# A change to a kernel

A Trainium2 kernel in raw Bass. Each change is traced through the code before it is run; then its result is given, and at the end why.

## The inputs

From the reference program:

~~~python
D_MODEL = 1024
BATCH = 1
SEQ = 512
DEPTH = 2
GRID_W = 64
GLA_HEADS = 4
GLA_DK = 64
GLA_DV = 128
GLA_RANK = 16
GLA_TAU = 16.0
GLA_CHUNK = 64
NA_HEADS = 8
NA_DH = 64
WIN_H = 8
WIN_W = 16
Q_BLOCK_W = 16
K_BLOCK_W = 32
N_EXPERTS = 32
N_GROUPS = 4
EXPERTS_PER_GROUP = N_EXPERTS // N_GROUPS
TOP_K = 2
D_EXPERT = 512
MOE_BLOCK = 128
GLA_QK_W = GLA_HEADS * GLA_DK
GLA_V_W = GLA_HEADS * GLA_DV
NA_W = NA_HEADS * NA_DH
MIX_W = GLA_V_W + NA_W
IN_W = 2 * GLA_QK_W + 2 * GLA_V_W + 2 * GLA_RANK + 3 * NA_W
EPS = 1e-6
NEG = -1e30
kernel_name = "hybrid_gla_natten_grouped_moe_encoder"
_drawn_inputs = setup_inputs
def setup_inputs(seed: int = 0) -> dict:
    key = jax.random.key(seed)
    ks = jax.random.split(key, 20)
    nrm = lambda k, s: jax.random.normal(k, s, jnp.float32)
    D = D_MODEL
    return {
        "x": nrm(ks[0], (BATCH, SEQ, D)),
        "c": nrm(ks[1], (BATCH, D)),
        "w_ada": nrm(ks[2], (DEPTH, D, 6 * D)) * (0.5 * D ** -0.5),
        "b_ada": nrm(ks[3], (DEPTH, 6 * D)) * 0.02,
        "attn_norm": 1.0 + 0.05 * nrm(ks[4], (DEPTH, D)),
        "ffn_norm": 1.0 + 0.05 * nrm(ks[5], (DEPTH, D)),
        "w_in": nrm(ks[6], (DEPTH, D, IN_W)) * D ** -0.5,
        "gla_gate_w": nrm(ks[7], (DEPTH, 2, GLA_RANK, GLA_QK_W)) * GLA_RANK ** -0.5,
        "gla_gate_b": 0.1 * nrm(ks[8], (DEPTH, 2, GLA_QK_W)),
        "gla_out_norm": 1.0 + 0.05 * nrm(ks[9], (DEPTH, GLA_DV)),
        "na_q_norm": 1.0 + 0.05 * nrm(ks[10], (DEPTH, NA_DH)),
        "na_k_norm": 1.0 + 0.05 * nrm(ks[11], (DEPTH, NA_DH)),
        "na_rpb": 0.02 * nrm(ks[12], (DEPTH, NA_HEADS, 2 * WIN_H - 1, 2 * WIN_W - 1)),
        "w_out": nrm(ks[13], (DEPTH, MIX_W, D)) * MIX_W ** -0.5,
        "router_w": nrm(ks[14], (D, N_EXPERTS)) * D ** -0.5,
        "router_b": 0.01 * nrm(ks[15], (N_EXPERTS,)),
        "w1": nrm(ks[16], (DEPTH, N_EXPERTS, D, D_EXPERT)) * D ** -0.5,
        "w3": nrm(ks[17], (DEPTH, N_EXPERTS, D, D_EXPERT)) * D ** -0.5,
        "w2": nrm(ks[18], (DEPTH, N_EXPERTS, D_EXPERT, D)) * D_EXPERT ** -0.5,
    }
def setup_inputs(seed=0):
    import zlib
    import numpy as np
    out = dict(_drawn_inputs(seed))
    spreads = {}
    factors = {'na_q_norm': 8.0, 'na_k_norm': 4.388, 'na_rpb': 8.0}
    for name, (base, spread) in spreads.items():
        noise = np.random.default_rng([zlib.crc32(name.encode()), seed]).standard_normal(out[name].shape)
        drawn = base * np.exp(spread * noise) if base else spread * noise
        out[name] = __import__('jax').numpy.asarray(drawn.astype(out[name].dtype))
    for name, factor in factors.items():
        out[name] = (out[name] * factor).astype(out[name].dtype)
    return out
~~~

## The kernel

This version passes the check below. Parts that the changes do not touch are left out, as marked.

~~~python
from contextlib import ExitStack
import concourse.bass as bass
from concourse import mybir
F32 = mybir.dt.float32
I32 = mybir.dt.int32
ALU = mybir.AluOpType
ACT = mybir.ActivationFunctionType
AX = mybir.AxisListType.X
P = 128
T = 512
D = 1024
L = 2
KD = D // P
TT = T // P
ROWS, COLS = 8, 64
# ... lines 16 to 23 left out
NEG = -1e30
TAU_INV = 1.0 / 16.0
# ... lines 26 to 28 left out
RPB_PAD = 16
KEY_AT = [0, 1, 3, 4]
RPB_OFF = [0, -8, -8, -16]
MASK_OF = [0, 1, 1, 2]
# ... lines 33 to 45 left out
    def at(self, l, n):
        assert self.first + n > 0
        return l * self.per + self.first + n
def tile_plan():
    t = [(("x", 1, tt, h), "ad"[h]) for tt in range(TT) for h in range(2)]
    t += [(("q", d), "a") for d in range(2)] + [(("ada", 0), "d"), (("ada", 0, 1), "d")]
    t += [(("k", d), "a") for d in range(2)] + [(("ada", 1), "d"), (("lf",), "a")]
    t += [(("v", 0, c), "a") for c in range(3)] + [(("ada", 2), "d"), (("v", 0, 3), "a")]
# ... lines 54 to 59 left out
    t += [(("ada", 3), "d"), (("ada", 3, 1), "d")] + [(("g", h), "a") for h in range(2)]
    t += [(("U", s), "d") for s in range(TT - 1)]
    t += [(("P", 7, c), "a") for c in range(TT)] + [(("g", h), "a") for h in range(2, 4)]
    fill = [[("kn", 0)], [("kn", 1)], [("kn", 2)], [("kn", 3)], [("vf", 0)],
            [("vf", 1), ("vt", 0, 0), ("vt", 0, 1)],
            [("ada", 4), ("vf", 2), ("vt", 1, 0), ("vt", 1, 1), ("vf", 3), ("vt", 2, 0), ("vt", 2, 1), ("vt", 3, 0),
             ("vt", 3, 1)]]
    who = {"kn": "d", "ada": "d", "kms": "a", "vf": "a", "vt": "a"}
    for n, lev in enumerate(LEVELS):
        for c in range(TT):
            t += [(("P", lev, c), "d")]
            t += [(("kms", n - 1), "a")] if c == 1 and 1 <= n <= 4 else []
        t += [(k, who[k[0]]) for k in fill[n]]
    for pre in ("qn", "o"):
# ... lines 74 to 85 stand in the diff
        elif kind == "x":
            t += [(("x", 2, at[0], h), "ad"[h]) for h in range(2)]
        else:
            t += [((kind, *at), "d")]
    t += [(("rank",), "d"), (("over",), "d"), (("slot",), "d"), (("slot2",), "d"), (("experts",), "d")]
    return t
def build(nc, A):
    plan = tile_plan()
    index = {key: n for n, (key, _) in enumerate(plan)}
    taken, seen = {}, {"a": 0, "d": 0}
    side = {("kn", i): 6 + i % 2 for i in range(4)}
# ... lines 97 to 99 left out
    mean_of = {"kn": "kms", "qn": "qms", "o": "oms"}
    def taken_at(key):
        if key[0] in mean_of:
            return index[(mean_of[key[0]], key[1])] + 0.5
        if key[0] == "S" and key[1] % 2 and key[2] == 0:
            return index[("S", key[1] - 1, 1)] + 0.5
        return index[key]
    order = sorted(plan, key=lambda e: taken_at(e[0]))
    for key, who in order:
        seen[who] += 1
        taken[key] = (who, seen[who])
    with ExitStack() as ctx:
        def sb(name, shape, dt=F32):
            return ctx.enter_context(nc.sbuf_tensor(name, shape, dt))
# ... lines 114 to 124 left out
        ident = sb("ident", [P, P])
# ... lines 126 to 129 left out
        after = sb("after", [P, P])
        before = sb("before", [P, P])
# ... lines 132 to 144 left out
        mx = sb("mx", [P, 2, 4])
        nmx = sb("nmx", [P, 2, 4])
        sm = sb("sm", [P, 2, 4])
        rsm = sb("rsm", [P, 2, 4])
# ... lines 149 to 183 left out
        qn = flat[:, 8192:8192 + 2048].rearrange("p (d t) -> p d t", d=4)
# ... lines 185 to 195 left out
        bm = [bm_early[:, h, :, :] for h in range(4)] + [bm_late[:, u, :, :] for u in range(2)]
        v_tm = z(2048).rearrange("p (c n) -> p c n", c=TT)
        sg = z(2048).rearrange("p (h n) -> p h n", h=4)
        assert Z == 6 * 4096
        cat = hT
# ... lines 201 to 205 left out
        P_sb = pool_a[:, 0:4096].rearrange("p (u c n) -> p u c n", u=4, c=4)
        PT_sb = pool_a[:, 4096:6144].rearrange("p (u c n) -> p u c n", u=2, c=4)
# ... lines 208 to 214 left out
        kn = pool_b[:, 0:2048].rearrange("p (d t) -> p d t", d=4)
        vn = pool_b[:, 2048:5632].rearrange("p (n f) -> p n f", n=7)
# ... lines 217 to 247 left out
        bank = [ctx.enter_context(nc.psum_tensor(f"bank{i}", [P, 512], F32)) for i in range(8)]
# ... lines 249 to 251 left out
        tile_ready = sig("tile_ready", len(plan))
        act_took = sig("act_took", seen["a"])
        dve_took = sig("dve_took", seen["d"])
# ... lines 255 to 285 left out
        cat_g = sig("cat_g", 1)
        bm_done = sig("bm_done", 8)
        smax_done, sexp_done = sig("smax_done", 8), sig("sexp_done", 8)
        prob_done = sig("prob_done", 8)
        on_done = sig("on_done", 4)
        cat_n = sig("cat_n", 4)
# ... lines 292 to 321 left out
        def pass_on(eng):
            eng.sem_inc(passed[id(eng)].s, 1)
# ... lines 324 to 328 left out
        def free_bank(pe, l, key):
            held = held_before(key)
            if held is not None:
                who, count = taken[held]
                took = act_took if who == "a" else dve_took
                pe.wait_ge(took.s, took.at(l, count))
            return bank_of(key)
# ... lines 336 to 340 left out
        def ap_of(v, off, dims):
            return bass.AP(tensor=v.tensor, offset=v.offset + off, ap=[v.ap[0]] + dims)
# ... lines 343 to 359 left out
        def _(sp):
# ... lines 361 to 376 left out
            for l in range(L):
# ... lines 378 to 382 left out
                def ada(m):
# ... lines 384 to 409 left out
                sp.wait_ge(tile_ready.s, tile_ready.at(l, index[("qn", 3)] + 1))
# ... lines 411 to 480 left out
        def _(pe):
            def mm(out, lhsT, rhs, start, stop):
                return nc.tensor.matmul(out, lhsT, rhs, start=start, stop=stop, skip_group_check=True)
# ... lines 484 to 501 left out
            for l in range(L):
                def norm_transposes(which, tt):
# ... lines 504 to 507 left out
                    for h in range(2):
                        out = free_bank(pe, l, ("x", which, tt, h))
                        for k in range(4):
                            rows = xn[0][tt] if which == 1 else x_sb[:, tt, :]
                            src = rows.rearrange("p (n k) -> p k n", k=KD)[:, 4 * h + k, :]
                            last = nc.tensor.transpose(out[:, k * P:(k + 1) * P], src, ident[:, :])
                        last.then_inc(tile_ready.s, 1)
                def hT_ready(which, tt):
                    pe.wait_ge(act_took.s, act_took.at(l, taken[("x", which, tt, 0)][1]))
                    pe.wait_ge(dve_took.s, dve_took.at(l, taken[("x", which, tt, 1)][1]))
# ... lines 518 to 520 left out
                def feature_tile(key, w, col):
# ... lines 522 to 524 left out
                    last.then_inc(tile_ready.s, 1)
                def token_tile(key, w, tokens):
# ... lines 527 to 529 left out
                    last.then_inc(tile_ready.s, 1)
                def ada_tile(n):
                    out = free_bank(pe, l, ("ada", n))
                    pe.wait_ge(ada_used.s, ada_used.at(l, 4 * (n + 1)))
                    if n in (0, 3):
                        mm(out[:, :], ones[:, :], acc[:, 0:512], True, True).then_inc(tile_ready.s, 1)
                        out = free_bank(pe, l, ("ada", n, 1))
                        mm(out[:, :], ones[:, :], acc[:, 512:1024], True, True).then_inc(tile_ready.s, 1)
                    else:
                        sum_chunk(out).then_inc(tile_ready.s, 1)
# ... lines 540 to 556 left out
                last.then_inc(tile_ready.s, 1)
# ... lines 558 to 563 left out
                pe.wait_ge(act_took.s, act_took.at(l, taken[("lf",)][1]))
                pe.wait_ge(gatew_in.s, gatew_in.at(l, 112))
                for c in range(TT):
                    out = free_bank(pe, l, ("z", c))
                    mm(out[:, :], lfx[:, c * P:(c + 1) * P], gatew[:, :], True, True).then_inc(tile_ready.s, 1)
# ... lines 569 to 572 left out
                for r in range(2):
                    for d in range(2):
# ... lines 575 to 578 left out
                        last.then_inc(tile_ready.s, 1)
                for c in range(2, 4):
                    token_tile(("v", 1, c), w, lambda k: hT[:, k, c * P:(c + 1) * P])
                for c in range(TT):
                    out = free_bank(pe, l, ("kx", c))
                    mm(out[:, 0:256], after[:, :], la[:, c, 0:256], True, True)
                    mm(out[:, 256:512], before[:, :], la[:, c, 256:512], True, True).then_inc(tile_ready.s, 1)
# ... lines 586 to 589 left out
                    last.then_inc(tile_ready.s, 1)
# ... lines 591 to 594 left out
                for s in range(TT - 1):
# ... lines 596 to 601 left out
                    last.then_inc(tile_ready.s, 1)
                def mean_tile(key, n, weights):
                    out = free_bank(pe, l, key)
                    pe.wait_ge(sq_done.s, sq_done.at(l, n + 1))
                    mm(out[:, :], weights[:, :], sq[:, n % 2, :], True, True).then_inc(tile_ready.s, 1)
                def level_tiles(lev, kv, qv, mean_of=None):
                    for m in range(2):
                        outs = [free_bank(pe, l, ("P", lev, 2 * m + half)) for half in range(2)]
                        for n in range(4):
                            at = (n % 2) * T + (2 * m + n // 2) * P
                            for half in range(2):
                                rows = slice(64 * half, 64 * half + 64)
                                last = mm(outs[half][:, n * P:(n + 1) * P], kv[rows, at:at + P], qv[rows, at:at + P],
                                          True, True)
                                if n == 3:
                                    last.then_inc(tile_ready.s, 1)
# ... lines 618 to 623 left out
                for n, lev in enumerate(LEVELS):
# ... lines 625 to 628 left out
                    while done < len(plan) and plan[done][0][0] in FILLERS:
                        key = plan[done][0]
                        if key[0] == "kn":
                            feature_tile(key, piece(6 + key[1] // 2), (key[1] % 2) * P)
                        elif key[0] == "ada":
# ... lines 634 to 636 left out
                        else:
                            out = free_bank(pe, l, key)
                            pe.wait_ge(act_took.s, act_took.at(l, taken[("vf", key[1])][1]))
                            for n7 in range(4 * key[2], min(4 * key[2] + 4, 7)):
                                last = nc.tensor.transpose(out[:, (n7 % 4) * P:(n7 % 4 + 1) * P],
                                                           ekx[:, key[1] % 2, n7 * 64:n7 * 64 + P], ident[:, :])
                            last.then_inc(tile_ready.s, 1)
                        done += 1
                for i, ms in ((0, None), (1, 0), (2, 1), (3, 2), (None, 3)):
                    if i is not None:
                        feature_tile(("qn", i), piece(10 + i // 2), (i % 2) * P)
# ... lines 648 to 653 stand in the diff
                    if i is not None:
                        out = free_bank(pe, l, ("o", i))
                        for c in range(TT):
                            o = out[:, c * P:(c + 1) * P]
                            mm(o, v_tm[:, c, i * P:(i + 1) * P], amat[:, c, i, :], True, False)
                            last = mm(o, st[:, c, i * P:(i + 1) * P], qd[:, i, c * P:(c + 1) * P], False, True)
# ... lines 660 to 702 stand in the diff
                def ranks(half):
                    out = bank_of(("rank",))
                    pe.wait_ge(mask_done.s, mask_done.at(l, half + 1))
                    at = 64 * half
                    mm(out[:, at:at + 64], before[:, :], mask[:, at:at + 64], half == 0, half == 1)
                    mm(out[:, at + 32:at + 64], ones[:, :], mask[:, at:at + 32], False, True)
                    if half == 0:
                        mm(out[:, 64:128], ones[:, :], R["first"][:, 0:64], False, False)
                    for tt in (2 * half, 2 * half + 1):
                        last = mm(out[0:NE, 160:161], mask[:, tt * NE:(tt + 1) * NE], ones[:, 0:1], False, tt == TT - 1)
                    return last
                for kind, *at in TAIL:
                    if kind == "y":
                        for m in range(at[1], at[2]):
                            pe.wait_ge(wo_in[m].s, wo_in[m].at(l, 16))
                            token_tile(("y", m, at[0]), wo_w[m], lambda k: cat[:, k, at[0] * P:(at[0] + 1) * P])
                    elif kind == "cv":
                        out = free_bank(pe, l, ("cv",))
                        pe.wait_ge(cv_in.s, cv_in.at(l, 1))
                        mm(out[:, 0:NE], ones[:, :], rwB_sum, True, True).then_inc(tile_ready.s, 1)
# ... lines 723 to 726 left out
                    else:
# ... lines 728 to 732 left out
                        last.then_inc(tile_ready.s, 1)
                ranks(1).then_inc(tile_ready.s, 1)
# ... lines 735 to 738 left out
                mm(out[:, NE:NE + 1], nov, ones[0:NE, 0:1], True, True).then_inc(tile_ready.s, 1)
# ... lines 740 to 743 left out
                last.then_inc(tile_ready.s, 1)
# ... lines 745 to 747 left out
                last.then_inc(tile_ready.s, 1)
# ... lines 749 to 752 left out
                mm(out[:, 0:NBLK], expert_of[0:64, :], ident[0:64, 0:NBLK], True, True).then_inc(tile_ready.s, 1)
                def turn(u, t, rnd):
# ... lines 755 to 757 left out
                    for k in range(KD):
                        src = xg[:, u, :].rearrange("p (n k) -> p k n", k=KD)[:, k, :]
# ... lines 760 to 773 left out
                def turn_g(t):
                    pe.wait_ge(blk["g_done"].s, turns(t))
                    pe.wait_ge(blk["gTs_done"].s, turns(t, 1))
                    for q in range(2):
                        src = sil[:, 256:512].rearrange("p (n q) -> p q n", q=2)[:, q, :]
# ... lines 779 to 813 left out
        def _(act):
# ... lines 815 to 819 left out
            F = nc.scalar.activation
# ... lines 821 to 824 left out
            F(ctmp[:, :], c_sb[:, :], ACT.Exp, scale=-1.0).then_inc(c_act.s, 1)
# ... lines 826 to 840 left out
            for l in range(L):
# ... lines 842 to 850 left out
                def tile(key):
                    return ready(act, l, key)
                def shift(tt):
                    b = tile(("x", 1, tt, 0))
                    for k in range(4):
                        last = F(hT[:, k, tt * P:(tt + 1) * P], b[:, k * P:(k + 1) * P], ACT.Identity,
                                 bias=B1[:, k:k + 1], scale=A1[:, k:k + 1])
                    last.then_inc(act_took.s, 1)
                def squares_of(which, tt):
                    src, at = (x_new if which == 1 else x_mid), 4 * (which - 1) + tt
                    act.wait_ge(src.s, l * TT + tt + 1)
                    link(l, F(flat[:, 8192:9216] if which == 1 else pool_a[:, 0:1024], x_sb[:, tt, :], ACT.Square,
                              accum_out=ssq[:, at:at + 1]))
# ... lines 864 to 871 left out
                def take_x(tt):
                    b = tile(("x", 2, tt, 0))
                    F(hT[:, 0:4, tt * P:(tt + 1) * P], b[:, :].rearrange("p (k n) -> p k n", k=4), ACT.Copy
                      ).then_inc(act_took.s, 1)
                def score_exp(half):
                    act.wait_ge(dve_took.s, dve_took.at(l, taken[("lg", 2 * half + 1)][1]))
                    at = slice(64 * half, 64 * half + 64)
                    F(R["score"][:, at], R["score"][:, at], ACT.Exp, scale=-1.0).then_inc(route_exp.s, 1)
                for tt in range(TT):
                    squares_of(1, tt), root_of(1, tt)
                if l == 0:
                    for l0 in range(L):
# ... lines 884 to 886 left out
                        for half in range(2):
                            rows = slice(64 * half, 64 * half + 64)
                            act.dma_start(par_all[rows, l0, 17:18], vec(A["na_q_norm"][l0], 1)).then_inc(par_in.s, 16)
                            act.dma_start(par_all[rows, l0, 18:19], vec(A["na_k_norm"][l0], 1)).then_inc(par_in.s, 16)
# ... lines 891 to 895 left out
                for d in range(2):
                    b = tile(("q", d))
                    for half in range(2):
                        for r in range(2):
                            F(q_all[64 * r:64 * r + 64, 2 * d + half, :], b[64 * half:64 * half + 64, :], ACT.Copy,
                              scale=0.125)
                    F(qT[:, d * T:(d + 1) * T], b[:, :], ACT.Copy, scale=0.125).then_inc(act_took.s, 1)
                for d in range(2):
                    b = tile(("k", d))
                    F(kT[:, d * T:(d + 1) * T], b[:, :], ACT.Copy).then_inc(act_took.s, 1)
                b = tile(("lf",))
                act.wait_ge(dve_took.s, dve_took.at(l, taken[("ada", 0)][1]))
                F(lfx[0:96, :], b[0:96, :], ACT.Copy).then_inc(act_took.s, 1)
                def take_v(m, c0, c1):
                    for c in range(c0, c1):
                        b = tile(("v", m, c))
                        F(v_tm[:, c, m * 256:(m + 1) * 256], b[:, 0:256], ACT.Copy).then_inc(act_took.s, 1)
                def take_gate(h):
                    b = tile(("g", h))
                    F(sg[:, h, :], b[:, :], ACT.Copy).then_inc(act_took.s, 1)
                take_v(0, 0, TT)
                for c in range(TT):
# ... lines 918 to 923 left out
                    F(t1, t1, ACT.Ln, bias=one_c[:, 0:1]).then_inc(ln_done.s, 1)
                take_v(1, 0, 2)
                for r in range(2):
                    for d in range(2):
                        b = tile(("b", r, d))
                        F(bT[:, r, d * T:(d + 1) * T], b[:, :], ACT.Copy).then_inc(act_took.s, 1)
                act.wait_ge(act_took.s, act_took.at(l, taken[("b", 1, 1)][1]))
                take_v(1, 2, TT)
                for c in range(TT):
# ... lines 933 to 935 left out
                    F(ekx[:, c % 2, :], b[:, :], ACT.Exp, scale=TAU_INV).then_inc(act_took.s, 1)
                for r in range(2):
                    to = slice(64 * r, 64 * r + 64)
                    for half in range(2):
                        rows = slice(64 * half, 64 * half + 64)
# ... lines 941 to 943 left out
                        last = F(dec[to].rearrange("p (d e) c -> p e d c", e=2)[:, half, :, :], ends, ACT.Exp,
                                 scale=TAU_INV)
                last.then_inc(dec_done.s, 1)
                def level_exp(n):
                    act.wait_ge(diff_q.s, diff_q.at(l, n + 1))
                    F(eq, eq, ACT.Exp, scale=TAU_INV).then_inc(exp_q.s, 1)
                    act.wait_ge(diff_k.s, diff_k.at(l, n + 1))
                    F(k_lev[n % 2], k_lev[n % 2], ACT.Exp, scale=TAU_INV).then_inc(exp_k.s, 1)
                take_gate(0), take_gate(1)
                level_exp(0)
                for c in range(TT):
                    b = tile(("P", 7, c))
                    F(amat_of(c), b[:, :].rearrange("p (c d i) -> p c d i", c=2, d=2), ACT.Copy
                      ).then_inc(act_took.s, 1)
                take_gate(2), take_gate(3)
                def squares(key, n):
                    b = tile(key)
                    if n >= 2:
                        ms = {"kn": "kms", "qn": "qms", "o": "oms"}
                        prev = [(a, i) for a in ("kn", "qn", "o") for i in range(4)][n - 2]
                        act.wait_ge(tile_ready.s, tile_ready.at(l, index[(ms[prev[0]], prev[1])] + 1))
                    F(sq[:, n % 2, :], b[:, :], ACT.Square).then_inc(sq_done.s, 1)
                def scales(key, n):
                    b = tile(key)
                    if n >= 2:
                        prev = [(a, i) for a in ("kn", "qn", "o") for i in range(4)][n - 2]
                        act.wait_ge(dve_took.s, dve_took.at(l, taken[prev][1]))
                    F(rt[:, n % 2, :], b[:, :], ACT.Ln, bias=eps_c[:, 0:1],
                      scale=1.0 if n < 8 else 1.0 / 128).then_inc(act_took.s, 1)
                    act.wait_ge(act_took.s, act_took.at(l, taken[key][1]))
                    F(rt[:, n % 2, :], rt[:, n % 2, :], ACT.Exp, scale=-0.5).then_inc(rt_done.s, 1)
                level_exp(1)
                for n, lev in enumerate(LEVELS):
                    if n < 5:
                        level_exp(n + 2)
                    if n == 6:
                        act.wait_ge(tile_ready.s, tile_ready.at(l, index[("P", LEVELS[5], TT - 1)] + 1))
                        link(l, F(sg_exp, sg[:, :, :], ACT.Exp, scale=-1.0))
                        link(l, F(sg_exp, sg_exp, ACT.Ln, bias=one_c[:, 0:1]))
                        F(sg_exp, sg_exp, ACT.Exp, scale=-1.0).then_inc(gexp_done.s, 1)
                    at = index[("P", lev, TT - 1)] + 1
                    while plan[at][0][0] in FILLERS:
                        key = plan[at][0]
                        at += 1
                        if key[0] == "kn":
                            squares(key, key[1])
                        elif key[0] != "ada":
                            b = tile(key)
                            f = key[1]
                            if key[0] == "vf":
                                if f >= 2:
                                    act.wait_ge(tile_ready.s, tile_ready.at(l, index[("vt", f - 2, 1)] + 1))
                                F(ekx[:, f % 2, :].rearrange("p (c r) -> p r c", r=ROWS),
                                  b[:, :].rearrange("p (r c) -> p r c", c=COLS), ACT.Copy).then_inc(act_took.s, 1)
                            else:
                                n0, n1 = 4 * key[2], min(4 * key[2] + 4, 7)
                                F(vn[:, n0:n1, f * P:(f + 1) * P],
                                  b[:, 0:(n1 - n0) * P].rearrange("p (n f) -> p n f", f=P), ACT.Copy
                                  ).then_inc(act_took.s, 1)
                    if n < 4:
                        scales(("kms", n), n)
                act.wait_ge(st_done.s, st_done.at(l, 1))
                act.wait_ge(tile_ready.s, tile_ready.at(l, index[("vt", 3, 1)] + 1))
                for h in range(8):
# ... lines 1008 to 1038 stand in the diff
                score_exp(0)
                take_x(2), store_rows(2)
                squares_of(2, 3), take_x(3), root_of(2, 3)
                score_exp(1)
                store_rows(3)
                act.wait_ge(counted.s, counted.at(l, 1))
                rounds0, more = reg_counts(act)
                t0 = rounds0 * 3
                def up_exp(u, t):
                    act.wait_ge(blk["up_ready"].s, turns(t))
                    act.wait_ge(blk["g_done"].s, turns(t, 1))
                    F(sil[:, 0:256], bank[2 + u][:, 0:256], ACT.Exp, scale=-1.0).then_inc(blk["up_exp"].s, 1)
                def take(t):
                    act.wait_ge(blk["gT_ready"].s, turns(t))
                    act.wait_ge(blk["y_ready"].s, turns(t, 1))
                    F(gTs, bank[1][:, 0:256], ACT.Copy).then_inc(blk["gTs_done"].s, 1)
# ... lines 1055 to 1068 left out
        def _(dve):
# ... lines 1070 to 1075 left out
            n0 = [0]
            def link0(ins):
                n0[0] += 1
                ins.then_inc(cstep.s, 1)
                dve.wait_ge(cstep.s, n0[0])
# ... lines 1081 to 1157 left out
            for l in range(L):
                steps[0] = 0
                def step(ins):
                    link(l, ins)
                def tile(key):
                    return ready(dve, l, key)
                def scaled(which, tt):
                    c0 = 4 * (which - 1) + tt
                    dve.wait_ge(rstd_done.s, rstd_done.at(l, c0 + 1))
                    if which == 1 and tt >= 2:
                        dve.wait_ge(tile_ready.s, tile_ready.at(l, index[("x", which, tt - 2, 1)] + 1))
# ... lines 1169 to 1208 left out
                dve.wait_ge(tile_ready.s, tile_ready.at(l, index[("x", 1, TT - 1, 1)] + 1))
                V.memset(lfx[96:97, :], 1.0)
                ada_chunk(0)
                b = tile(("ada", 0))
                V.tensor_copy(g1_bc[:, 0:512], b[:, :]).then_inc(dve_took.s, 1)
                V.tensor_copy(g1_bc[:, 512:1024], ready(dve, l, ("ada", 0, 1))[:, :]).then_inc(dve_took.s, 1)
                ada_chunk(1)
                b = tile(("ada", 1))
# ... lines 1217 to 1219 left out
                b = tile(("ada", 2))
# ... lines 1221 to 1224 left out
                for c in range(TT):
# ... lines 1226 to 1229 left out
                    dve.wait_ge(dve_took.s, dve_took.at(l, taken[("z", c)][1]))
# ... lines 1231 to 1239 left out
                dve.wait_ge(act_took.s, act_took.at(l, taken[("b", 1, 1)][1]))
                level_diff(0)
                for c in range(TT):
                    b = tile(("kt", c))
                    dve.wait_ge(act_took.s, act_took.at(l, taken[("kx", c)][1]))
# ... lines 1245 to 1247 left out
                    dve.wait_ge(dve_took.s, dve_took.at(l, taken[("kt", c)][1]))
# ... lines 1249 to 1253 left out
                for s in range(TT - 1):
                    b = tile(("U", s))
                    for r, c, to in ((0, s, s + 1), (1, TT - 1 - s, TT - 2 - s)):
                        rows = slice(64 * r, 64 * r + 64)
# ... lines 1258 to 1266 left out
                    dve.wait_ge(dve_took.s, dve_took.at(l, taken[("U", s)][1]))
                V.tensor_tensor(qd[:, :, :], qd[:, :, :], q_all, ALU.mult).then_inc(st_done.s, 1)
                dve.wait_ge(st_done.s, st_done.at(l, 1))
                def level_q(n):
                    dve.wait_ge(exp_q.s, exp_q.at(l, n + 1))
                    if n >= 2:
                        dve.wait_ge(tile_ready.s, tile_ready.at(l, index[("P", LEVELS[n - 2], TT - 1)] + 1))
# ... lines 1274 to 1278 left out
                    b = tile(("kn", i))
# ... lines 1280 to 1286 left out
                for n, lev in enumerate(LEVELS):
                    if n < 6:
                        level_q(n + 1)
                    for c in range(TT):
                        b = tile(("P", lev, c))
                        if n == 0:
                            dve.wait_ge(act_took.s, act_took.at(l, taken[("P", 7, c)][1]))
# ... lines 1294 to 1299 left out
                    dve.wait_ge(dve_took.s, dve_took.at(l, taken[("P", lev, TT - 1)][1]))
                    at = index[("P", lev, TT - 1)] + 1
                    while plan[at][0][0] in FILLERS:
                        key = plan[at][0]
                        at += 1
                        if key[0] == "ada":
# ... lines 1306 to 1311 left out
                def query_tile(i):
                    b = tile(("qn", i))
                    dve.wait_ge(rt_done.s, rt_done.at(l, 4 + i + 1))
                    V.scalar_tensor_tensor(
                        out=ap_of(qn[:, i, :], T - 1, [[-1, ROWS], [-ROWS, COLS]]),
                        in0=b[:, :].rearrange("p (r c) -> p r c", c=COLS), scalar=qscale[:, 0:1],
                        in1=rt[:, i % 2, :].rearrange("p (r c) -> p r c", c=COLS), op0=ALU.mult, op1=ALU.mult
                    ).then_inc(dve_took.s, 1)
                step(V.tensor_scalar(qscale[:, :], par[:, 17:18], 0.125, None, ALU.mult))
                for i in range(4):
                    query_tile(i)
                    if i == 0:
                        dve.wait_ge(gexp_done.s, gexp_done.at(l, 1))
                    last = V.tensor_tensor(sg[:, i, :], sg[:, i, :], sg_exp[:, i, :], ALU.mult)
                    if i == 0:
                        ada_sum(22, 23)
                last.then_inc(gate_done.s, 1)
                b = tile(("ada", 5))
# ... lines 1330 to 1367 stand in the diff
                    tmp = pool_c[:, (m % 2) * 256:(m % 2 + 1) * 256]
                    V.tensor_tensor(tmp, b[:, 0:256], g1_bc[:, cols], ALU.mult).then_inc(dve_took.s, 1)
                    dve.wait_ge(dve_took.s, dve_took.at(l, taken[("y", m, tt)][1]))
                    last = V.tensor_tensor(x_sb[:, tt, cols], x_sb[:, tt, cols], tmp, ALU.add)
                    if m == 3:
                        last.then_inc(x_mid.s, 1)
                def v4(a, half):
                    return a[:, 64 * half:64 * half + 64].rearrange("p (t g e) -> p (t g) e", g=NG, e=EG)
                def te(a):
                    return a.rearrange("p (t e) -> p t e", e=NE)
# ... lines 1378 to 1389 left out
                def choose(half):
                    at = slice(64 * half, 64 * half + 64)
# ... lines 1392 to 1427 left out
                for kind, *at in TAIL:
# ... lines 1429 to 1431 left out
                    elif kind == "cv":
                        b = tile(("cv",))
                        V.tensor_copy(cvec, b[:, 0:NE]).then_inc(dve_took.s, 1)
                        dve.wait_ge(dve_took.s, dve_took.at(l, taken[("cv",)][1]))
# ... lines 1436 to 1462 left out
                dve.wait_ge(dve_took.s, dve_took.at(l, taken[("rank",)][1]))
# ... lines 1464 to 1563 left out
                def gate_y(u, t):
                    dve.wait_ge(blk["y_ready"].s, turns(t))
                    dve.wait_ge(blk["y_free"].s, turns(t, 3))
                    for nh in range(2):
                        rows = slice(64 * nh, 64 * nh + 64)
# ... lines 1569 to 1596 left out
        def _(pool):
            G_ = nc.gpsimd
            n0 = [0]
# ... lines 1600 to 1624 left out
            for l in range(L):
# ... lines 1626 to 1628 left out
                        pool.wait_ge(tile_ready.s, tile_ready.at(l, index[("P", LEVELS[n - 2], TT - 1)] + 1))
# ... lines 1630 to 1638 left out
                pool.wait_ge(tile_ready.s, tile_ready.at(l, index[("P", 0, TT - 1)] + 1))
                for h in range(8):
# ... lines 1641 to 1644 left out
                    for m in range(3):
                        src = ap_of(gtab[:, h, :], RPB_PAD - 8 * m, [[1, 32], [31, ROWS]])
# ... lines 1647 to 1714 left out
~~~

## The check

Each version is built for the chip and then run in the instruction-level simulator with its race detector on. The run must end, and the outputs must be finite and agree with the reference within bounds. A version can fail by a data race, a semaphore race, a deadlock, NaN or inf, wrong values, a read of memory that it has not written, or a refusal by the build. The simulator fills memory that was never written with NaN and refuses most reads of bytes that still belong to an earlier tile. The race detector takes semaphore waits and drains, with what follows from them, as order. Queue order serves between TensorE's matmuls and transposes, except in the row-tile case below; on another engine it does not order a compute instruction's write after an earlier compute instruction's read, whatever the distance. It also counts as data races, when nothing orders them, two engines on one PSUM bank and 32-partition quadrant, reads included; two matmuls from different row tiles of one tiling mode into one bank and quadrant; and two Pool instructions in which different Q7 cores both read or both write the same 16 partitions, the cores being counted from each operand's start partition. A wait on an engine's compute instruction covers its earlier compute instructions. Most reads of SBUF or PSUM bytes last written under another tensor's name are refused, padding included.

## Change 1, to the kernel above

~~~diff
--- before.py
+++ after.py
@@ -74,12 +74,13 @@
         ms = pre[0] + "ms"
         t += [((pre, 0), "d"), ((pre, 1), "d"), ((ms, 0), "a")]
         t += [((pre, 2), "d"), ((ms, 1), "a"), ((pre, 3), "d"), ((ms, 2), "a"), ((ms, 3), "a")]
-        t += [(("ada", 5), "d")] if pre == "qn" else []
-    for d in range(5):
-        if d < 4:
+        t += [(("ada", 5), "d")] + [(("S", r, i), "d") for i in range(2) for r in range(2)] if pre == "qn" else []
+    for d in range(4):
+        if d >= 2:
             t += [(("S", 2 * d + r, i), "d") for i in range(2) for r in range(2)]
-        if d >= 1:
-            t += [(("PT", 2 * d - 2 + r, i), "a") for r in range(2) for i in range(2)]
+        t += [(("PT", 2 * d + r, i), "a") for r in range(2) for i in range(2)]
+        if d == 0:
+            t += [(("S", 2 + r, i), "d") for i in range(2) for r in range(2)]
     for kind, *at in TAIL:
         if kind == "y":
             t += [(("y", m, at[0]), "d") for m in range(at[1], at[2])]
@@ -648,6 +649,43 @@
                     if ms is not None:
                         mean_tile(("qms", ms), 4 + ms, mean64)
                 ada_tile(5)
+                def scores(n):
+                    pe.wait_ge(dve_took.s, dve_took.at(l, taken[("qn", n)][1]))
+                    for i in range(2):
+                        outs = [free_bank(pe, l, ("S", 2 * n + r, i)) for r in range(2)]
+                        for cb in (2 * i, 2 * i + 1):
+                            q0 = T - P * (cb + 1)
+                            for r in range(2):
+                                rows = slice(64 * r, 64 * r + 64)
+                                last = mm(outs[r][:, (cb % 2) * 256:(cb % 2 + 1) * 256], qn[rows, n, q0:q0 + P],
+                                          kn[rows, n, KEY_AT[cb] * 64:KEY_AT[cb] * 64 + 256], True, True)
+                                if cb % 2:
+                                    last.then_inc(tile_ready.s, 1)
+                def turned(n):
+                    for g in (2 * n, 2 * n + 1):
+                        pe.wait_ge(prob_done.s, prob_done.at(l, g + 1))
+                        for i in range(2):
+                            out = free_bank(pe, l, ("PT", g, i))
+                            for cb in (2 * i, 2 * i + 1):
+                                for half in range(2):
+                                    last = nc.tensor.transpose(
+                                        out[:, (cb % 2) * 256 + half * P:(cb % 2) * 256 + (half + 1) * P],
+                                        P_sb[:, g % 4, cb, half * P:(half + 1) * P], ident[:, :])
+                            last.then_inc(tile_ready.s, 1)
+                def heads_out(d):
+                    pe.wait_ge(act_took.s, act_took.at(l, taken[("PT", 2 * d + 1, 1)][1]))
+                    if d >= 2:
+                        pe.wait_ge(cat_n.s, cat_n.at(l, d - 1))
+                    for cb in range(4):
+                        q0 = T - P * (cb + 1)
+                        for half in range(2):
+                            for r in range(2):
+                                g = 2 * d + r
+                                last = mm(bank[6 + d % 2][64 * r:64 * r + 64, q0:q0 + P],
+                                          vn[:, KEY_AT[cb] + 2 * half, g * 64:(g + 1) * 64],
+                                          PT_sb[:, r, cb, half * P:(half + 1) * P], half == 0, half == 1)
+                    last.then_inc(on_done.s, 1)
+                scores(0)
                 pe.wait_ge(dve_took.s, dve_took.at(l, taken[("P", 0, TT - 1)][1]))
                 pe.wait_ge(st_done.s, st_done.at(l, 1))
                 for i, ms in ((0, None), (1, 0), (2, 1), (3, 2), (None, 3)):
@@ -660,43 +698,11 @@
                         last.then_inc(tile_ready.s, 1)
                     if ms is not None:
                         mean_tile(("oms", ms), 8 + ms, ones)
-                for n in range(6):
-                    if n < 4:
-                        pe.wait_ge(dve_took.s, dve_took.at(l, taken[("qn", n)][1]))
-                        for i in range(2):
-                            outs = [free_bank(pe, l, ("S", 2 * n + r, i)) for r in range(2)]
-                            for cb in (2 * i, 2 * i + 1):
-                                q0 = T - P * (cb + 1)
-                                for r in range(2):
-                                    rows = slice(64 * r, 64 * r + 64)
-                                    last = mm(outs[r][:, (cb % 2) * 256:(cb % 2 + 1) * 256], qn[rows, n, q0:q0 + P],
-                                              kn[rows, n, KEY_AT[cb] * 64:KEY_AT[cb] * 64 + 256], True, True)
-                                    if cb % 2:
-                                        last.then_inc(tile_ready.s, 1)
-                    if n >= 2:
-                        d = n - 2
-                        pe.wait_ge(act_took.s, act_took.at(l, taken[("PT", 2 * d + 1, 1)][1]))
-                        if d >= 2:
-                            pe.wait_ge(cat_n.s, cat_n.at(l, d - 1))
-                        for cb in range(4):
-                            q0 = T - P * (cb + 1)
-                            for half in range(2):
-                                for r in range(2):
-                                    g = 2 * d + r
-                                    last = mm(bank[6 + d % 2][64 * r:64 * r + 64, q0:q0 + P],
-                                              vn[:, KEY_AT[cb] + 2 * half, g * 64:(g + 1) * 64],
-                                              PT_sb[:, r, cb, half * P:(half + 1) * P], half == 0, half == 1)
-                        last.then_inc(on_done.s, 1)
-                    for g in (2 * n - 2, 2 * n - 1) if 1 <= n < 5 else ():
-                        pe.wait_ge(prob_done.s, prob_done.at(l, g + 1))
-                        for i in range(2):
-                            out = free_bank(pe, l, ("PT", g, i))
-                            for cb in (2 * i, 2 * i + 1):
-                                for half in range(2):
-                                    last = nc.tensor.transpose(
-                                        out[:, (cb % 2) * 256 + half * P:(cb % 2) * 256 + (half + 1) * P],
-                                        P_sb[:, g % 4, cb, half * P:(half + 1) * P], ident[:, :])
-                            last.then_inc(tile_ready.s, 1)
+                turned(0)
+                scores(1)
+                for n in (2, 3):
+                    scores(n), heads_out(n - 2), turned(n - 1)
+                heads_out(2), turned(3), heads_out(3)
                 pe.wait_ge(cat_g.s, cat_g.at(l, 1))
                 pe.wait_ge(cat_n.s, cat_n.at(l, 4))
                 mask = R["mask"]
@@ -1008,31 +1014,40 @@
                     src = bass.AP(tensor=rpb_pad.tensor, offset=rpb_pad[l][h * RPB_W:h * RPB_W + 1].offset,
                                   ap=[[1, 16], [31, 8], [1, 265]])
                     act.dma_start(gtab[:, h, :], src).then_inc(gtab_in.s, 16)
+                def exps(h):
+                    act.wait_ge(smax_done.s, smax_done.at(l, h + 1))
+                    for cb in range(4):
+                        last = F(P_sb[:, h % 4, cb, :], P_sb[:, h % 4, cb, :], ACT.Exp,
+                                 bias=nmx[:, h % 2, cb:cb + 1], accum_out=sm[:, h % 2, cb:cb + 1])
+                    last.then_inc(sexp_done.s, 1)
+                def take_turned(g):
+                    for i in range(2):
+                        b = tile(("PT", g, i))
+                        F(PT_sb[:, g % 2, 2 * i:2 * i + 2, :].rearrange("p c n -> p (c n)"), b[:, :], ACT.Copy
+                          ).then_inc(act_took.s, 1)
+                def take_out(d):
+                    act.wait_ge(on_done.s, on_done.at(l, d + 1))
+                    src = ap_of(bank[6 + d % 2][:, :], T - 1, [[-1, ROWS], [-ROWS, COLS]])
+                    F(cat[:, 4 + d, :].rearrange("p (r c) -> p r c", c=COLS), src, ACT.Copy).then_inc(cat_n.s, 1)
                 for pre, n0 in (("qn", 4), ("o", 8)):
                     ms = pre[0] + "ms"
-                    squares((pre, 0), n0), squares((pre, 1), n0 + 1)
+                    if pre == "o":
+                        squares((pre, 0), n0), exps(0), squares((pre, 1), n0 + 1), exps(1)
+                    else:
+                        squares((pre, 0), n0), squares((pre, 1), n0 + 1)
                     for i in range(4):
                         scales((ms, i), n0 + i)
                         if i < 2:
                             squares((pre, i + 2), n0 + i + 2)
-                for h in range(11):
+                take_turned(0), take_turned(1)
+                exps(2), exps(3)
+                for h in range(4, 10):
                     if h < 8:
-                        act.wait_ge(smax_done.s, smax_done.at(l, h + 1))
-                        for cb in range(4):
-                            last = F(P_sb[:, h % 4, cb, :], P_sb[:, h % 4, cb, :], ACT.Exp,
-                                     bias=nmx[:, h % 2, cb:cb + 1], accum_out=sm[:, h % 2, cb:cb + 1])
-                        last.then_inc(sexp_done.s, 1)
-                    if 2 <= h < 10:
-                        g = h - 2
-                        for i in range(2):
-                            b = tile(("PT", g, i))
-                            F(PT_sb[:, g % 2, 2 * i:2 * i + 2, :].rearrange("p c n -> p (c n)"), b[:, :], ACT.Copy
-                              ).then_inc(act_took.s, 1)
-                    if h >= 4 and h % 2 == 0:
-                        d = (h - 4) // 2
-                        act.wait_ge(on_done.s, on_done.at(l, d + 1))
-                        src = ap_of(bank[6 + d % 2][:, :], T - 1, [[-1, ROWS], [-ROWS, COLS]])
-                        F(cat[:, 4 + d, :].rearrange("p (r c) -> p r c", c=COLS), src, ACT.Copy).then_inc(cat_n.s, 1)
+                        exps(h)
+                    take_turned(h - 2)
+                    if h % 2 == 0:
+                        take_out((h - 4) // 2)
+                take_out(3)
                 squares_of(2, 0), root_of(2, 0), take_x(0)
                 squares_of(2, 1), root_of(2, 1), store_rows(0), take_x(1)
                 squares_of(2, 2), root_of(2, 2), store_rows(1)
@@ -1330,38 +1345,46 @@
                 step(own_column(b[:, 0:256], A1[:, :], step))
                 V.scalar_tensor_tensor(out=A1[:, :], in0=A1[:, :], scalar=1.0, in1=par[:, 8:16], op0=ALU.add,
                                        op1=ALU.mult).then_inc(dve_took.s, 1)
-                for i in range(4):
+                def score_head(h):
+                    dve.wait_ge(bm_done.s, bm_done.at(l, h + 1))
+                    for cb in range(4):
+                        if cb % 2 == 0:
+                            b = tile(("S", h, cb // 2))
+                            pass_on(dve)
+                        last = V.tensor_tensor_reduce(
+                            out=P_sb[:, h % 4, cb, :], in0=b[:, (cb % 2) * 256:(cb % 2 + 1) * 256],
+                            in1=bm[h % 6][:, MASK_OF[cb], :], scale=1.0, scalar=3.0 * NEG,
+                            op0=ALU.add, op1=ALU.max, accum_out=mx[:, h % 2, cb:cb + 1])
+                        if cb % 2:
+                            last.then_inc(dve_took.s, 1)
+                    dve.wait_ge(dve_took.s, dve_took.at(l, taken[("S", h, 1)][1]))
+                    V.tensor_scalar(nmx[:, h % 2, :], mx[:, h % 2, :], -1.0, None, ALU.mult
+                                    ).then_inc(smax_done.s, 1)
+                def divide(g):
+                    dve.wait_ge(sexp_done.s, sexp_done.at(l, g + 1))
+                    step(V.reciprocal(rsm[:, g % 2, :], sm[:, g % 2, :]))
+                    for cb in range(4):
+                        last = V.tensor_scalar(P_sb[:, g % 4, cb, :], P_sb[:, g % 4, cb, :],
+                                               rsm[:, g % 2, cb:cb + 1], None, ALU.mult)
+                    last.then_inc(prob_done.s, 1)
+                def gated(i):
                     b = tile(("o", i))
                     dve.wait_ge(rt_done.s, rt_done.at(l, 8 + i + 1))
                     V.scalar_tensor_tensor(out=cat[:, i, :], in0=b[:, :], scalar=par[:, 16:17], in1=rt[:, i % 2, :],
                                            op0=ALU.mult, op1=ALU.mult).then_inc(dve_took.s, 1)
                     dve.wait_ge(dve_took.s, dve_took.at(l, taken[("o", i)][1]))
-                    last = V.tensor_tensor(cat[:, i, :], cat[:, i, :], sg[:, i, :], ALU.mult)
-                last.then_inc(cat_g.s, 1)
-                for h in range(9):
+                    return V.tensor_tensor(cat[:, i, :], cat[:, i, :], sg[:, i, :], ALU.mult)
+                score_head(0), score_head(1)
+                divide(0)
+                gated(0)
+                divide(1)
+                gated(1), gated(2)
+                gated(3).then_inc(cat_g.s, 1)
+                for h in range(2, 9):
                     if h < 8:
-                        dve.wait_ge(bm_done.s, bm_done.at(l, h + 1))
-                        for cb in range(4):
-                            if cb % 2 == 0:
-                                b = tile(("S", h, cb // 2))
-                                pass_on(dve)
-                            last = V.tensor_tensor_reduce(
-                                out=P_sb[:, h % 4, cb, :], in0=b[:, (cb % 2) * 256:(cb % 2 + 1) * 256],
-                                in1=bm[h % 6][:, MASK_OF[cb], :], scale=1.0, scalar=3.0 * NEG,
-                                op0=ALU.add, op1=ALU.max, accum_out=mx[:, h % 2, cb:cb + 1])
-                            if cb % 2:
-                                last.then_inc(dve_took.s, 1)
-                        dve.wait_ge(dve_took.s, dve_took.at(l, taken[("S", h, 1)][1]))
-                        V.tensor_scalar(nmx[:, h % 2, :], mx[:, h % 2, :], -1.0, None, ALU.mult
-                                        ).then_inc(smax_done.s, 1)
-                    if h >= 1:
-                        g = h - 1
-                        dve.wait_ge(sexp_done.s, sexp_done.at(l, g + 1))
-                        step(V.reciprocal(rsm[:, g % 2, :], sm[:, g % 2, :]))
-                        for cb in range(4):
-                            last = V.tensor_scalar(P_sb[:, g % 4, cb, :], P_sb[:, g % 4, cb, :],
-                                                   rsm[:, g % 2, cb:cb + 1], None, ALU.mult)
-                        last.then_inc(prob_done.s, 1)
+                        score_head(h)
+                    if h >= 3:
+                        divide(h - 1)
                 def add_y(m, tt):
                     b = tile(("y", m, tt))
                     cols = slice(m * 256, (m + 1) * 256)
~~~

### Trace

1. The hunks in order.
 - `tile_plan`: S tiles of heads 0 and 1 move in after `("ada", 5)`, ahead of the o tiles. The S/PT loop is rewritten. This changes `index`, and with it the `tile_ready` targets and the `taken` counts.
 - PE, first part: `scores`, `turned` and `heads_out` are defined; `scores(0)` runs before the o tiles.
 - PE, second part: the old six-trip loop becomes `turned(0)`, `scores(1)`, two trips, and a tail. It touches banks 6/7, `prob_done`, `on_done`, `cat_n`.
 - ACT: `exps(0)` and `exps(1)` go between the o squares; `take_turned(0)` and `take_turned(1)` now come before `exps(2)`.
 - DVE: `score_head(0)`, `score_head(1)`, `divide(0)` and `divide(1)` are mixed with `gated`; the loop then starts at 2.

2. DVE take order against `taken`. `taken_at` places S(1,0) just after S(0,1), so DVE's counts run S(0,0), S(0,1), S(1,0), S(1,1). `score_head(0), score_head(1)` takes them so. The o tiles are counted at their oms index plus 0.5, after these S tiles, and `gated(0..3)` comes after both heads. The counts agree; S of heads 2 and up follow the o tiles in both.

3. ACT take order. The `oms` scales come in the "o" trip, before `take_turned(0)`. PT tiles are then taken for g = 0, 1, then 2 to 7 in the loop `range(4, 10)` as `h - 2`. The plan has all PT after `oms`, in rising g. The counts agree.

4. Could `exps(0)` between squares stall the start? `exps(0)` needs `smax_done` 1, from `score_head(0)`, which needs S(0,0) and S(0,1). PE issues `scores(0)` before the o tiles, after a wait on `dve_took` of `("qn", 0)`, and DVE runs all four `query_tile` calls before. `divide(0)` needs `sexp_done` 1, from `exps(0)`, which comes before `squares(("o", 1))`. `gated(0)` waits on `rt_done` 9, from `scales(("oms", 0))`, which needs `exps(1)` first, and that needs only `score_head(1)`, already issued ahead of `divide(0)`. No cycle there.

5. Buffer reuse. `sm[:, 0]` is written by `exps(2)`; its earlier reader is the reciprocal of `divide(0)`. ACT reaches `exps(2)` after `take_turned(0)`, whose tile PE makes only after `prob_done` 1, incremented by the last instruction of `divide(0)`; that closes it. `nmx[:, 0]` is rewritten by `score_head(2)` after `divide(0)` waited for `sexp_done` 1, so `exps(0)` has read it. P_sb slots 0 and 1 are now written before the o matmuls; whether `amat` or `st` lies under `pool_a[:, 0:4096]` stands in left-out lines, so this stays open.

6. Plan order of the S/PT part, run by hand. d = 0: PT of g 0,1, then S of heads 2,3. d = 1: no S (`if d >= 2`), PT of g 2,3. d = 2: S of 4,5, PT of 4,5. d = 3: S of 6,7, PT of 6,7. Let k = index of PT(2,0). Then S(2,0), S(3,0), S(2,1), S(3,1) are k-4 to k-1; PT(2,0), PT(2,1), PT(3,0), PT(3,1) are k to k+3; S(4,0), S(5,0), S(4,1), S(5,1) are k+4 to k+7.

7. PE issue order: `turned(0)`, `scores(1)`, then for n = 2 `scores(n), heads_out(n - 2), turned(n - 1)`. So S(4,·) and S(5,·) are issued before PT(2,·) and PT(3,·). The plan has them the other way round. Old order for comparison: plan at d = 2 listed S of 4,5 then PT of 2,3, and the old PE trip n = 2 did the same. Does something absorb the swap? `tile_ready` is one counter, raised once per tile in PE order, while the consumers wait for `index + 1` in plan order (the printed `tile_ready.at(l, index[...] + 1)` waits show the scheme; `ready` itself is left out). Nothing printed reorders it.

8. What follows for PE. After `scores(1)` the count within the layer is k. `free_bank` for S(4,0) and S(5,0) waits on the previous holder of the bank. `heads_out` writes banks 6 and 7 directly while PT and S tiles are live, so the rotation is taken to be over banks 0 to 5; the lines of `bank_of` and `held_before` are left out. With six banks S(4,0) follows k-2 = S(2,1), and S(5,0) follows k-1 = S(3,1), both taken by DVE in heads 2 and 3. The count reaches k+2. Then S(4,1), index k+6, follows index k = PT(2,0), so PE waits for `act_took` at PT(2,0) before issuing it.

9. Who can release that? ACT takes PT(2,0) in `take_turned(2)`, at h = 4, after `exps(4)`. `exps(4)` waits for `smax_done` 5, from `score_head(4)`. `score_head(4)` first waits for `tile(("S", 4, 0))`, that is `tile_ready` at k+5. PE is held at k+2, and k+5 needs three more tiles behind its own wait. The cycle is PE on ACT, ACT on DVE, DVE on PE. All three streams are strictly ordered by their waits, so no schedule escapes.

10. Does another bank count save it? With five banks S(5,0) follows PT(2,0), with four S(4,0) does; the cycle is the same and earlier. Only a rotation of eight would let the four S tiles pass, and banks 6/7 belong to `heads_out` there. Even then DVE would read S(4,0) on a count raised by the wrong tile. The fault stands either way, though its form would then be a race or wrong values.

11. Weighing. The earlier new accesses that can be checked are ordered; whether `amat` or `st` lies under `P_sb` is unseen. The plan/PE mismatch at S of heads 4,5 against PT of 2,3 is certain on every schedule, and under the six-bank rotation it stops PE at S(4,1) in layer 0. The forecast is a hang; a data race on an unseen overlay or a stale bank is the lesser possibility.

Verdict before the run: it deadlocks (chance of passing: 4 in 100).

### Result

The version deadlocked.

~~~text
DeadlockException: Deadlock detected!
simulate(): machine quiescent with 17 timeline(s) still parked — deadlock:
  Core 0: PE waits for ACT, ACT waits for DVE, DVE waits for PE.
  The program has branches, so an instruction said to be still to come may never run.
  Core 0: PE is stuck at I-2697 (EventSemaphore, just before kernel.py:484): act_took (Sem101) is 61 and must be >= 62. ACT I-5671 (Activation, kernel.py:1026) would add 1, but comes 4 instructions after I-5666, where ACT is stuck; 92 more instructions w
~~~

## Trying a fix

Steps 7 to 9 found it: PE needs act_took 62, likely PT(2,0), from I-5671, while ACT stands at I-5666, likely `exps(4)`. The message is cut. The plan must list S 4,5 before PT 2,3; moving PE's `turned(1)` earlier would deadlock on `divide(3)`. S 6,7 need the same.

~~~diff
--- before.py
+++ after.py
@@ -77,6 +77,6 @@
         t += [(("ada", 5), "d")] + [(("S", r, i), "d") for i in range(2) for r in range(2)] if pre == "qn" else []
     for d in range(4):
-        if d >= 2:
-            t += [(("S", 2 * d + r, i), "d") for i in range(2) for r in range(2)]
+        if d in (1, 2):
+            t += [(("S", 2 * d + 2 + r, i), "d") for i in range(2) for r in range(2)]
         t += [(("PT", 2 * d + r, i), "a") for r in range(2) for i in range(2)]
         if d == 0:
~~~

The plan becomes PT 0,1; S 2,3; S 4,5; PT 2,3; S 6,7; PT 4,5; PT 6,7, which is PE's order, with every tile once. Counts by ACT and DVE keep their order. With six banks, each new holder's release depends only on tiles already issued. The remaining risk is that early writes to P_sb overlap a buffer placed in left-out lines, which the deadlock could have hidden. Chance of passing: 84 in 100.

The patched version passed the check.

The patched version passed in the simulator; it was not run on a chip. The patch cures the fault: it changes only where `tile_plan` lists the S tiles of heads 4 to 7, adds no wait and gives up nothing of the change. The six-bank rotation in the forecast remains a guess at left-out lines. The pass shows no overlap of the early `P_sb` writes that the check refuses.

## Why change 1 failed

The deciding rule comes from the code: tiles must be issued in plan order, because bank holders and `tile_ready` targets are derived from it. Before the change the plan's trip d = 2 and PE's trip n = 2 both put S of 4,5 before PT of 2,3. On a chip (not run) the same waits would hang; the Trainium skill's page on debugging hangs names unsatisfiable semaphore waits as a cause.

The trace in hindsight. The forecast was right. Steps 6 and 7 decided it by laying plan order beside PE order, and step 9 closed the cycle. Two details are false. Step 9 says that `score_head(4)` first waits for S(4,0), but the code waits for `bm_done` 5 before that. The message has DVE waiting for PE, so DVE was not held there and the cycle stands. Step 10 says that with eight banks the form would be a race or wrong values. By the scheme of step 7 it would be a deadlock too. PE would issue the four S tiles, PT(2,0) and PT(2,1), reach k+6, and wait in `turned(1)` for `prob_done` 4. That comes from `divide(3)`, which DVE runs after `score_head(4)`, and `score_head(4)` waits for S(4,1) at `tile_ready` k+7.

Step 8 rested on left-out `bank_of` and `held_before` lines. The message's `act_took` count fits the wait on PT(2,0), though it does not confirm the six banks. Step 5's open doubt about `P_sb` over `amat` or `st` is settled for the simulator: the patched version keeps those writes and passes.

To carry over. When a hand-written plan yields bank holders and semaphore targets, and a change moves tiles in the plan or in the issuing engine's stream, lay the plan's order beside the issuing engine's order tile by tile, for the middle trips too.
